# A change to a kernel

A Trainium2 kernel in Tile for eight cores. Each change is traced through the code before it is run; then its result is given, and at the end why.

## The inputs

From the reference program:

~~~python
D_MODEL = 1024
BATCH = 1
SEQ = 1024
DEPTH = 2
GRID_W = 64
CTX_LEN = 256
N_MIXERS = 4
MIX_CONV = 0
MIX_POOL = 1
MIX_MLA = 2
MIX_CHUNK = 3
BRANCH = D_MODEL
EPS = 1e-6
CONV_WIDTH = 31
POOL_WINDOWS = (2, 4, 8, 16)
POOL_GROUP = BRANCH // len(POOL_WINDOWS)
MLA_HEADS = D_MODEL // 128
MLA_NOPE = 128
MLA_ROPE = 64
MLA_V = 128
MLA_Q_RANK = 3 * D_MODEL // 8
MLA_KV_RANK = D_MODEL // 4
MLA_KVC = MLA_KV_RANK + MLA_ROPE
MLA_SCALE = (MLA_NOPE + MLA_ROPE) ** -0.5
ROPE_THETA = 10000.0
Q_BLOCK = 128
CHUNK = 128
CHUNK_GROUPS = 8
CHUNK_GC = BRANCH // CHUNK_GROUPS
kernel_name = 'hybrid_interleaved_diffusion_block'
_drawn_inputs = setup_float32
def setup_float32(seed: int = 0) -> dict:
    key = jax.random.key(0)
    ks = iter(jax.random.split(key, 40))
    def nrm(shape, s):
        return jax.random.normal(next(ks), shape, jnp.float32) * s
    nA, nB, nC, nD = (_n_layers_of(k) for k in range(N_MIXERS))
    D, E = D_MODEL, BRANCH
    HQK = MLA_HEADS * (MLA_NOPE + MLA_ROPE)
    HKV = MLA_HEADS * (MLA_NOPE + MLA_V)
    HV = MLA_HEADS * MLA_V
    return {
        'x': nrm((BATCH, SEQ, D), 1.0),
        'c': nrm((BATCH, D), 1.0),
        'ctx': nrm((BATCH, CTX_LEN, D), 1.0),
        'c_ctx': nrm((D,), 1.0),
        'norm_g': 1.0 + nrm((DEPTH, D), 0.05),
        'w_mod': nrm((DEPTH, D, 3 * D), 0.5 * D ** -0.5),
        'b_mod': nrm((DEPTH, 3 * D), 0.01),
        'cv_w_in': nrm((nA, D, 3 * E), D ** -0.5),
        'cv_dw': nrm((nA, CONV_WIDTH, E), CONV_WIDTH ** -0.5),
        'cv_db': nrm((nA, E), 0.01),
        'cv_ln_g': 1.0 + nrm((nA, E), 0.05),
        'cv_ln_b': nrm((nA, E), 0.01),
        'cv_w_out': nrm((nA, E, D), E ** -0.5),
        'pl_w_in': nrm((nB, D, 2 * E), D ** -0.5),
        'pl_w_grp': nrm((nB, len(POOL_WINDOWS), POOL_GROUP, POOL_GROUP), POOL_GROUP ** -0.5),
        'pl_scale': 1.0 + nrm((nB, E), 0.05),
        'pl_w_out': nrm((nB, E, D), E ** -0.5),
        'ml_w_in': nrm((nC, D, MLA_KVC + MLA_Q_RANK + HV), D ** -0.5),
        'ml_q_norm': 1.0 + nrm((nC, MLA_Q_RANK), 0.05),
        'ml_kv_norm': 1.0 + nrm((nC, MLA_KV_RANK), 0.05),
        'ml_w_uq': nrm((nC, MLA_Q_RANK, HQK), MLA_Q_RANK ** -0.5),
        'ml_w_ukv': nrm((nC, MLA_KV_RANK, HKV), MLA_KV_RANK ** -0.5),
        'ml_nope_norm': 1.0 + nrm((nC, 2, MLA_NOPE), 0.05),
        'ml_rope_norm': 1.0 + nrm((nC, 2, MLA_ROPE), 0.05),
        'ml_w_out': nrm((nC, HV, D), HV ** -0.5),
        'ch_w_in': nrm((nD, D, 3 * E), D ** -0.5),
        'ch_ln_g': 1.0 + nrm((nD, E), 0.05),
        'ch_ln_b': nrm((nD, E), 0.01),
        'ch_w_s': nrm((nD, CHUNK_GROUPS, CHUNK, CHUNK), CHUNK ** -0.5),
        'ch_b_s': 1.0 + nrm((nD, CHUNK, CHUNK_GROUPS), 0.05),
        'ch_w_out': nrm((nD, E, D), E ** -0.5),
    }
def setup_float32(seed=0):
    import zlib
    import numpy as np
    out = dict(_drawn_inputs(seed))
    spreads = {}
    factors = {'norm_g': 3.738,
     'b_mod': 6.801,
     'cv_db': 8.0,
     'cv_ln_g': 8.0,
     'cv_ln_b': 33.185,
     'pl_scale': 6.262}
    for name, (base, spread) in spreads.items():
        noise = np.random.default_rng([zlib.crc32(name.encode()), seed]).standard_normal(out[name].shape)
        drawn = base * np.exp(spread * noise) if base else spread * noise
        out[name] = jnp.asarray(drawn.astype(out[name].dtype))
    for name, factor in factors.items():
        out[name] = (out[name] * factor).astype(out[name].dtype)
    return out
def setup_inputs():
    return {k: jnp.asarray(v).astype(jnp.bfloat16) for k, v in setup_float32(0).items()}
~~~

## The kernel

This version passes the check below.

~~~python
import numpy as np
import ml_dtypes
import concourse.bass as bass
from concourse import mybir
from concourse.libnrt import PhysicalAddress, get_dma_mask_from_physical, logical_to_physical_core_id
BF = mybir.dt.bfloat16
F32 = mybir.dt.float32
ACT = mybir.ActivationFunctionType
ALU = mybir.AluOpType
AX = ("core_a", "core_b", "hbm")
EPS = 1e-6
P = 128
H = 144
def input_shard_spec():
    return {
        "x": (None, AX, None),
        "w_mod": (None, None, AX),
        "b_mod": (None, AX),
        "cv_dw": (None, None, AX),
        "cv_db": (None, AX),
    }
def _consts():
    bf = ml_dtypes.bfloat16
    cm = np.zeros((P, 256), np.float32)
    cm[:, :P] = np.eye(P)
    cm[np.arange(P), P + np.arange(P) % 32] = 1
    L = 1024
    tab = np.zeros((8, P, 544), np.float32)
    for core in range(8):
        t = core * P + np.arange(P)
        for g in range(4):
            h = 1 << g
            tab[core, :, g * P:(g + 1) * P] = 1.0 / (np.minimum(t + h, L) - np.maximum(t - h, 0))
        for w in range(2):
            i = core * P - 8 + 16 * w + np.arange(P)
            tab[core, :, 512 + w] = (i >= 0) & (i < L)
        for i in range(8):
            if core > 0:
                tab[core, (core - 1) * 16 + 8 + i, 514 + i] = 1
            if core < 7:
                tab[core, (core + 1) * 16 + i, 522 + i] = 1
    return cm.astype(bf), tab.reshape(8 * P, 544).astype(bf)
def kernel(tc, ins, outs):
    nc = tc.nc
    out = outs[0]
    cm_np, tab_np = _consts()
    cm_d = nc.inline_tensor(cm_np, name="cmask")
    tab_d = nc.inline_tensor(tab_np, name="ctab")
    G8 = [list(range(8))]
    V, S, T, PL = nc.vector, nc.scalar, nc.tensor, nc.gpsimd
    dma = nc.sync.dma_start
    dma2 = nc.scalar.dma_start
    pools = [tc.tile_pool(name="sb", bufs=1), tc.tile_pool(name="ps", bufs=8, space=bass.MemoryType.PSUM)]
    sb, pp = [p.__enter__() for p in pools]
    def st(shape, dt=BF, name=None, tag=None):
        return sb.tile(shape, dt, name=name, tag=tag or name)
    def ps(dt=F32, name="psb"):
        return pp.tile([P, 512 if dt == F32 else 1024], dt, name=name, tag="ps")
    def after(a, b, sync=False):
        cls = mybir.DependencyClass.Sync if sync else mybir.DependencyClass.NoSync
        tc.add_manual_dep(a.ins, b.ins.name, mybir.DependencyInfo(cls, mybir.DependencyReason.DATA), reason="order")
        return a
    vrc = st([8, P], BF, "vrc")
    vra = st([22, P], BF, "vra")
    cm = st([P, 256], BF, "cm")
    xo = st([P, 1024], BF, "xo")
    wm = [st([P, 8, 384], BF, f"wm{i}") for i in range(2)]
    wmr = [ins["w_mod"][i].rearrange("(k p) n -> p k n", p=P) for i in range(2)]
    dma(out=xo[:], in_=ins["x"][0])
    dma2(out=cm[:], in_=cm_d[:, :])
    dma(out=wm[0][:], in_=wmr[0])
    dma(out=vrc[:], in_=ins["c"][0].rearrange("(k p) -> k p", p=P))
    ident = cm[:, 0:P]
    mask = cm[:, P:P + 32]
    ones = st([P, P], BF, "ones")
    V.memset(ones[:], 1.0)
    onesf = st([P, P], F32, "onesf")
    PL.memset(onesf[:], 1.0)
    nhalf = st([P, 2], F32, "nhalf")
    V.memset(nhalf[:], -0.5)
    warm = st([P, 1], BF, "warm")
    S.activation(warm[:], ones[:, 0:1], ACT.Silu)
    dma(out=vra[0:16, :], in_=ins["norm_g"][:, :].rearrange("a (k p) -> (a k) p", p=P))
    dma(out=vra[16:22, :], in_=ins["b_mod"][:, :].rearrange("a (m p) -> (a m) p", p=P))
    xe = st([16, 1024], BF, "xe")
    pid = nc.sync.partition_id()
    w0 = st([P, 8, 3, P], BF, "w0")
    wi = ins["cv_w_in"][0].rearrange("(k p) n -> p k n", p=P)
    def load_w0(j):
        return dma(out=w0[:, :, j, :], in_=wi[:, :, bass.ds(pid * P + j * 1024, P)])
    load_w0(1)
    dma(out=xe[0:8, :], in_=ins["x"][0, 0:8, :])
    dma(out=xe[8:16, :], in_=ins["x"][0, 120:128, :])
    vrb = st([32, P], BF, "vrb")
    PL.memset(vrb[:], 0.0)
    dwr = st([31, P], BF, "dwr")
    dma(out=dwr[:], in_=ins["cv_dw"][0])
    dma(out=vrb[0:8, :], in_=ins["cv_ln_g"][0].rearrange("(k p) -> k p", p=P))
    dma(out=vrb[8:16, :], in_=ins["cv_ln_b"][0].rearrange("(k p) -> k p", p=P))
    dma(out=vrb[24:25, :], in_=ins["cv_db"][:, :])
    marks = st([P, 16], BF, "marks")
    nmark = [0]
    def mark():
        n = nmark[0]
        nmark[0] += 1
        return after(PL.memset(marks[0:1, n:n + 1], 0.0), cc.last_trigger)
    xg = [st([P, 8, 2, P], BF, f"xg{i}") for i in range(4)]
    modg = [st([P, 8, 3], F32, f"modg{i}") for i in range(2)]
    edg = st([P, 1024], BF, "edg")
    sgr = st([P, 8, H], BF, "sgr")
    yrx = st([P, 8, H + 4], BF, "yrx")
    V.memset(yrx[:], 1.0)
    yr = yrx[:, :, 2:H + 2]
    shared = xg + modg + [edg, sgr, yrx]
    ctx = tc.collective(replica_groups=G8, shared_outs=[t[:] for t in shared], sems=len(shared) + 4)
    cc = ctx.__enter__()
    sem = {id(t): s for t, s in zip(shared, cc.sems)}
    fsem = cc.sems[len(shared):]
    def gather(dst, src, pat):
        inc = cc.remote_dma_broadcast_einops(dst[:], src, remote_sem=sem[id(dst)], repeat=pat)
        cc.wait_inc(sem[id(dst)], inc, acquire=[dst[:]])
        return mark()
    def a2a(dst, src_tile):
        src = src_tile[:]
        src = bass.AP(src.tensor, src.offset, [list(src.ap[0]), [P, 8], [1, H]])
        view = dst[:, :, 2:H + 2] if dst is yrx else dst[:]
        inc = cc.remote_dma_broadcast_einops(view, src, remote_sem=sem[id(dst)],
                                             rearrange="R p S f -> S p R f")
        cc.wait_inc(sem[id(dst)], inc, acquire=[dst[:]])
        return mark()
    def spin(n, src, dep=None, w=512):
        pj = ps(F32, "pj")
        for _ in range(n):
            r = T.matmul(pj[:, 0:w], ident, src, start=True, stop=True)
            if dep is not None:
                after(r, dep)
        return r
    ss2 = st([P, 2], F32, "ss2")
    ssx = st([P, 1], F32, "ssx")
    junk = st([P, 512], BF, "junk")
    junk2 = st([P, 512], BF, "junk2")
    S.activation(junk[:], xo[:, 0:512], ACT.Square, scale=1.0 / 32, accum_out=ss2[:, 0:1])
    V.scalar_tensor_tensor(junk2[:], xo[:, 512:1024], 1.0 / 1024, xo[:, 512:1024], ALU.mult, ALU.mult, accum_out=ss2[:, 1:2])
    rx = st([P, 1], F32, "rx")
    rxo = V.scalar_tensor_tensor(rx[:], ss2[:, 0:1], EPS, ss2[:, 1:2], ALU.add, ALU.add)
    PL.tensor_tensor(rx[:], rx[:], nhalf[:, 0:1], ALU.pow)
    xh = st([P, 1024], BF, "xh")
    xs = st([P, 8, P], BF, "xs")
    xT = st([P, 8, H], BF, "xT")
    tpx = ps(BF, "tpx")
    pch = [None]
    def pc(r):
        if pch[0] is not None:
            after(r, pch[0])
        pch[0] = r
        return r
    def warmup(n, w):
        pj = ps(F32, "pj")
        for _ in range(n):
            pc(T.matmul(pj[:, 0:w], ident, xo[:, 0:w], start=True, stop=True))
    for k in range(8):
        t = T.transpose(tpx[:, k * P:(k + 1) * P], xo[:, k * P:(k + 1) * P], ident)
        if k == 0:
            after(t, rxo, True)
        pc(t)
    warmup(1, 256)
    def prep_x(i):
        c = slice(256 * i, 256 * i + 256)
        V.tensor_scalar(xh[:, c], xo[:, c], rx[:], None, ALU.mult)
        tp = ps(BF, "tp")
        for j in range(2):
            pc(T.transpose(tp[:, j * P:(j + 1) * P], xh[:, (2 * i + j) * P:(2 * i + j + 1) * P], ident))
        return tp
    def send_x(i, tp, dep=None):
        r = (S.copy if i == 1 else V.tensor_copy)(xs[:, 2 * i:2 * i + 2, :].rearrange("p k f -> p (k f)"), tp[:, 0:256])
        if dep is not None:
            after(r, dep, True)
        return gather(xg[i], xs[:, 2 * i:2 * i + 2, :], "R p k f -> S p R k f")
    cp0 = send_x(0, prep_x(0))
    warmup(1, 256)
    tv = ps(BF, "tv")
    pc(T.transpose(tv[:, 0:8], vrc[:, :], ident[0:8, 0:8]))
    vecc = st([P, 8], F32, "vecc")
    V.tensor_copy(vecc[:], tv[:, 0:8])
    tva = ps(BF, "tva")
    pc(T.transpose(tva[:, 0:22], vra[:, :], ident[0:22, 0:22]))
    sc_ = st([P, 8], BF, "silc")
    vec = st([P, 22], F32, "vec")
    V.tensor_copy(vec[:], tva[:, 0:22])
    silc = S.activation(sc_[:], vecc[:], ACT.Silu)
    after(S.copy(xT[:, :, 8:136], tpx[:, :].rearrange("p (k f) -> p k f", k=8)), silc)
    tp1 = prep_x(1)
    tp2 = prep_x(2)
    mods = [st([P, 3], F32, f"mods{i}") for i in range(2)]
    def mod(i, w, dep=None, vdep=None):
        pm = ps(F32, "pm")
        for m in range(3):
            for k in range(8):
                r = T.matmul(pm[:, 32 * m:32 * m + w], wm[i][:, k, m * P:(m + 1) * P], sc_[:, k:k + 1].broadcast_to([P, w]),
                             start=k == 0, stop=k == 7, skip_group_check=True)
                if dep is not None:
                    after(r, dep)
                else:
                    pc(r)
                    if m == 1 and k == 7:
                        pmm1 = r
        m = V.tensor_tensor(mods[i][:], pm[:, 0:96:32], vec[:, 16 + 3 * i:19 + 3 * i], ALU.add)
        if vdep is not None:
            after(m, vdep)
        gather(modg[i], mods[i][:], "R p m -> S p R m")
        return (r if dep is not None else pmm1), m
    def mod_vec(i, dep=None):
        A = st([P, 8], F32, f"A{i}")
        mg = modg[i][:].rearrange("p r m -> p (r m)")
        a = V.scalar_tensor_tensor(A[:], mg[:, 8:16], 1.0, vec[:, 8 * i:8 + 8 * i], ALU.add, ALU.mult)
        if dep is not None:
            after(a, dep)
        return A, mg[:, 0:8], mg[:, 16:24]
    pmm, modv = mod(0, 24)
    A0, sh0, gt0 = mod_vec(0)
    after(load_w0(0), pmm, True)
    tp3 = prep_x(3)
    send_x(1, tp1, modv)
    send_x(2, tp2, modv)
    cp3 = send_x(3, tp3, modv)
    gather(edg, xe[:], "R p f -> S (R p) f")
    after(load_w0(2), cp3, True)
    warmup(1, 512)
    pdw = ps(F32, "pdw")
    for p in range(4):
        for j in range(4):
            pc(T.matmul(pdw[32 * p:32 * p + 32, 8 * j:8 * j + 8], dwr[:, 32 * j:32 * j + 32], ident[0:31, p:32:4],
                        start=True, stop=True, tile_position=(0, 32 * p), skip_group_check=True))
    warmup(4, 512)
    lasttp = pch[0]
    after(dma(out=wm[1][:], in_=wmr[1]), cp3, True)
    tab = st([P, 544], BF, "tab")
    after(dma(out=tab[:], in_=tab_d[bass.ds(pid * P, P), :]), cp3, True)
    sel = tab[:, 514:530]
    wo0 = st([P, 8, 1024], BF, "wo0")
    wo1 = st([P, 8, 1024], BF, "wo1")
    wpl = st([P, 8, 2048], BF, "wpl")
    wgrp = st([P, 4, 2, 256], BF, "wgrp")
    plsb = st([P, 1024], BF, "plsb")
    wo0r = ins["cv_w_out"][0].rearrange("(k p) n -> p k n", p=P)
    wo1r = ins["pl_w_out"][0].rearrange("(k p) n -> p k n", p=P)
    wplr = ins["pl_w_in"][0].rearrange("(k p) n -> p k n", p=P)
    for hh in range(2):
        s4 = slice(4 * hh, 4 * hh + 4)
        after(dma(out=wo0[:, s4, :], in_=wo0r[:, s4, :]), cp3, True)
    after(dma(out=wpl[:, 0:2, 0:1024], in_=wplr[:, 0:2, 0:1024]), cp3, True)
    sh0b = st([P, 8], BF, "sh0b")
    V.tensor_copy(sh0b[:], sh0)
    w0s = st([P, 3, 8, P], BF, "w0s")
    def scale_w0(j, k0=0, k1=8, dep=None):
        for k in range(k0, k1):
            w = V.tensor_scalar(w0s[:, j, k, :], w0[:, k, j, :], A0[:, k:k + 1], None, ALU.mult)
            if j == 2:
                after(w, dep or bacp)
        return w
    bias0 = st([P, 3], F32, "bias0")
    scale_w0(1)
    lasts0 = scale_w0(0)
    onw = st([P, 512], BF, "onw")
    PL.memset(onw[:], 1.0)
    pin = [[ps(F32, "pin") for _ in range(2)] for _ in range(2)]
    def inproj(acc, j, h, i, last=True):
        r = None
        for kk in range(2):
            k = 2 * i + kk
            r = T.matmul(acc[:, :], w0s[:, j, k, :], xg[i][:, 4 * h:4 * h + 4, kk, :], start=k == 0, stop=last and k == 7)
        return r
    def inproj_h(h, i):
        inproj(pin[h][1], 1, h, i)
        r = inproj(pin[h][0], 0, h, i, False)
        if i == 3:
            r = T.matmul(pin[h][0][:, :], dba[:], onw[:], start=False, stop=True)
        return r
    pb0 = ps(F32, "pb0")
    def bias_mm(n, j, dep):
        for k in range(8):
            m = T.matmul(pb0[:, n:n + 1], w0[:, k, j, :], sh0b[:, k:k + 1], start=k == 0, stop=k == 7, skip_group_check=True)
            after(m, dep)
        return m
    for h in range(2):
        r = after(inproj(pin[h][1], 1, h, 0), lasttp)
    tvb = ps(BF, "tvb")
    after(T.transpose(tvb[:, 0:32], vrb[:, :], ident[0:32, 0:32]), r)
    pinb = bias_mm(0, 1, r)
    for h in range(2):
        pin0 = inproj(pin[h][0], 0, h, 0, False)
    pin1 = bias_mm(2, 0, pin0)
    for i in (1, 2):
        for h in range(2):
            inproj_h(h, i)
    V.tensor_scalar(bias0[:, 0:1], pb0[:, 0:1], 0.5, None, ALU.mult)
    V.tensor_copy(bias0[:, 2:3], pb0[:, 2:3])
    dba = st([P, P], BF, "dba")
    bacp = V.tensor_scalar(dba[:], ident, bias0[:, 2:3], None, ALU.mult)
    vecb = st([P, 32], F32, "vecb")
    V.tensor_copy(vecb[:], tvb[:, 0:32])
    lng, lnb, db = vecb[:, 0:8], vecb[:, 8:16], vecb[:, 24:25]
    dwt = st([P, 4, 8], BF, "dwt")
    S.copy(dwt[:].rearrange("p j q -> p (j q)"), pdw[:, 0:32])
    w4 = st([P, 4, 8, 32], BF, "w4")
    for j in range(4):
        after(V.tensor_tensor(w4[:, j], dwt[:, j, :].unsqueeze(2).broadcast_to([P, 8, 32]),
                              mask.unsqueeze(1).broadcast_to([P, 8, 32]), ALU.mult), lasts0)
    scale_w0(2, 0, 4)
    inproj_h(0, 3)
    lastb1 = inproj(pin[1][1], 1, 1, 3)
    YW = 1024 + 32
    y4 = st([P, 4, YW], BF, "y4")
    PL.memset(y4[:, :, 0:16], 0.0)
    PL.memset(y4[:, :, 1024:YW], 0.0)
    th = st([P, 1024], BF, "th")
    ygp = st([P, 4 + 1024 + 8], BF, "ygp")
    PL.memset(ygp[:, 0:4], 0.0)
    PL.memset(ygp[:, 1028:1036], 0.0)
    sgp = st([P, 1024 + 16], BF, "sgp")
    ycp = st([P, 1024 + 16], BF, "ycp")
    for t in (sgp, ycp):
        PL.memset(t[:, 0:8], 0.0)
        PL.memset(t[:, 1032:1040], 0.0)
    def glu(h):
        sl = slice(512 * h, 512 * h + 512)
        a = S.activation(th[:, sl], pin[h][1][:, :], ACT.Tanh, scale=0.5, bias=bias0[:, 0:1])
        d = V.scalar_tensor_tensor(ygp[:, 4 + 512 * h:516 + 512 * h], th[:, sl], 1.0, pin[h][0][:, :], ALU.add, ALU.mult)
        return a, d
    def rep_mm(acc, j, n0, off, n):
        for p in range(4):
            rows = slice(0, P) if n < 512 else slice(32 * j, 32 * j + 32)
            m = T.matmul(acc[32 * p:32 * p + 32, n0:n0 + n], ident[rows, 32 * j:32 * j + 32], ygp[rows, off + p:off + p + n],
                         start=True, stop=True, tile_position=(rows.start, 32 * p), skip_group_check=True)
            after(m, order[0])
        return m
    pgc = {}
    def gmm(h, ks, dep):
        if h not in pgc:
            pgc[h] = ps(F32, "pgc")
        for k in ks:
            m = T.matmul(pgc[h][:, :], w0s[:, 2, k, :], xg[k // 2][:, 4 * h:4 * h + 4, k % 2, :], start=k == 0, stop=k == 7)
            after(m, dep)
        return m
    def gact(h):
        return after(S.activation(sgp[:, 8 + 512 * h:520 + 512 * h], pgc[h][:, :], ACT.Silu, bias=bias0[:, 1:2]), lastcp)
    def evict(h, pys, plan, adep, vdep):
        for j in range(4):
            dst = y4[:, j, 12 + 512 * h:524 + 512 * h]
            if plan[j] == "A":
                adep = after(S.copy(dst, pys[j][:, :]), adep)
            else:
                vdep = after(V.tensor_copy(dst, pys[j][:, :]), vdep)
        return adep, vdep
    order = [gmm(0, range(2), lastb1)]
    _, lastd = glu(0)
    pys = [ps(F32, "py") for _ in range(4)]
    for j in range(4):
        lastrep = rep_mm(pys[j], j, 0, 1, 512)
    for kk in range(2):
        after(T.matmul(pin[1][0][:, :], w0s[:, 0, 6 + kk, :], xg[3][:, 4:8, kk, :], start=False, stop=False), lastrep)
    lastab = after(T.matmul(pin[1][0][:, :], dba[:], onw[:], start=False, stop=True), lastrep)
    bias_mm(1, 2, lastab)
    lasta, d1 = glu(1)
    lastcp, lastd = evict(0, pys, "AAAV", lasta, lastd)
    after(d1, lastd)
    order[0] = gmm(0, range(2, 3), lastab)
    order[0], _ = mod(1, 1, order[0], d1)
    pys = [ps(F32, "py") for _ in range(4)]
    for j in range(4):
        lastrep = rep_mm(pys[j], j, 0, 513, 512)
    lastcp, lastd = evict(1, pys, "VAVA", lastcp, d1)
    order[0] = lastrep
    for c0, cn in ((0, 480), (480, 272), (752, 272)):
        pc = ps(F32, "pc")
        for q in range(8):
            for j in range(4):
                lastc = T.matmul(pc[32 * j:32 * j + 32, 0:cn], w4[:, j, q, :], y4[:, j, c0 + 4 * q:c0 + 4 * q + cn],
                                 start=q == 0, stop=q == 7, tile_position=(0, 32 * j))
                after(lastc, order[0])
        if c0 == 0:
            py = ps(F32, "py")
            order[0] = lastc
            for j in range(4):
                order[0] = rep_mm(py, j, 4 * j, 1025, 4)
            lastd = after(V.tensor_copy(y4[:, :, 1036:1040], py[:, 0:16].rearrange("p (j c) -> p j c", j=4)), lastd)
            lastd = after(V.tensor_copy(bias0[:, 1:2], pb0[:, 1:2]), lastd)
            scale_w0(2, 4, 8, lastd)
        if c0 == 480:
            yev = V.tensor_scalar(ycp[:, 8 + c0:8 + c0 + cn], pc[:, 0:cn], 0.5, db, ALU.mult, ALU.add)
        else:
            S.activation(ycp[:, 8 + c0:8 + c0 + cn], pc[:, 0:cn], ACT.Identity, scale=0.5, bias=db)
    evm = a2a(yrx, ycp)
    gmm(0, range(3, 8), lastc)
    gact(0)
    g1m = gmm(1, range(4), lastc)
    gt1 = modg[1][:].rearrange("p r m -> p (r m)")[:, 16:24]
    dgt = st([P, 8, P], BF, "dgt")
    after(V.tensor_tensor(dgt[:], ident.unsqueeze(1).broadcast_to([P, 8, P]), gt1.unsqueeze(2).broadcast_to([P, 8, P]), ALU.mult), yev)
    gtb = st([P, 1024], BF, "gtb")
    idA, idB = ident, cm[:, 112:128]
    def gram(pq, src, k):
        a, b = src[:, k, 0:P], src[:, k, 16:H]
        T.matmul(pq[:, 0:P], a, a, start=k == 0, stop=k == 7, skip_group_check=True)
        return T.matmul(pq[:, P:H], b, src[:, k, P:H], start=False, stop=k == 7, skip_group_check=True)
    ids = st([P, P], BF, "ids")
    after(V.tensor_scalar(ids[:], ident, 1.0 / 1024, None, ALU.mult), lasts0)
    def diag_of(pq, dst, add):
        V.scalar_tensor_tensor(junk[:, P:H], pq[:, P:H], 1024 * add, ids[:, 112:128], ALU.add, ALU.mult, accum_out=dst[:, 1:2])
        V.scalar_tensor_tensor(junk[:, 0:P], pq[:, 0:P], 1024 * add, ids[:], ALU.add, ALU.mult, accum_out=dst[:, 0:1])
    val = st([P, 2], F32, "val")
    after(V.tensor_copy(val[:], tab[:, 512:514]), yev)
    drsb = []
    def spread(col, dt, name, dep=None, vdep=None, adep=None):
        d = st([P, H], dt, name)
        v = V.tensor_scalar(d[:, 0:P], idA, col[:, 0:1], None, ALU.mult)
        if vdep is not None:
            after(v, vdep)
        if adep is None:
            PL.tensor_scalar(d[:, P:H], idB, col[:, 1:2], None, ALU.mult)
        else:
            drsb.append(after(S.activation(d[:, P:H], idB, ACT.Copy, scale=col[:, 1:2]), adep))
        pb = ps(F32, "pb")
        r = T.matmul(pb[:, 0:H], (ones if dt == BF else onesf)[:], d[:], start=True, stop=True)
        if dep is not None:
            after(r, dep)
        return pb[:, 0:H], r
    pgr = ps(F32, "pgr")
    for r in range(8):
        m = T.matmul(pgr[:, 0:P + 1], yrx[:, r, 2:P + 2], yrx[:, r, 1:P + 2], start=r == 0, stop=r == 7, skip_group_check=True)
        after(m, g1m)
        lastgr = T.matmul(pgr[:, P + 1:H + 2], yrx[:, r, 18:H + 2], yrx[:, r, P + 2:H + 3], start=False, stop=r == 7,
                          skip_group_check=True)
    gmm(1, range(4, 8), lastgr)
    g1a = gact(1)
    mu = st([P, 2], F32, "mu")
    m2 = st([P, 2], F32, "m2")
    rs = st([P, 2], F32, "rs")
    V.tensor_scalar(mu[:], pgr[:, 0:H + 2:H + 1], 1.0 / 1024, None, ALU.mult)
    V.scalar_tensor_tensor(m2[:], mu[:], 1.0, mu[:], ALU.mult, ALU.mult)
    diag_of(pgr[:, 1:H + 1], rs, EPS)
    for w in range(2):
        eps = V.tensor_scalar(rs[:, w:w + 1], rs[:, w:w + 1], m2[:, w:w + 1], EPS, ALU.subtract, ALU.max)
    rsp = PL.tensor_tensor(rs[:], rs[:], nhalf[:], ALU.pow)
    evg = a2a(sgr, sgp)
    after(cc.last_trigger, rsp)
    gtcs = []
    pmu, pbm = spread(mu, BF, "dmu", None, eps)
    mub = st([P, H], BF, "mub")
    mubc = V.tensor_copy(mub[:], pmu)
    for h in range(2):
        pgt = ps(F32, "pgt")
        after(T.matmul(pgt[:, :], ones[:], dgt[:, 4 * h:4 * h + 4, :], start=True, stop=True), pbm)
        gtc = S.copy(gtb[:, 512 * h:512 * h + 512], pgt[:, :])
        gtcs.append(gtc)
    u = st([P, 8, H], BF, "u")
    def u_sub(q, E):
        s2 = slice(2 * q, 2 * q + 2)
        return E.tensor_tensor(u[:, s2], yr[:, s2], mub[:].unsqueeze(1).broadcast_to([P, 2, H]), ALU.subtract)
    prs, pbr = spread(rs, BF, "drs", None, mubc, g1a)
    u_sub(0, V)
    u_sub(1, V)
    after(u_sub(2, PL), evg)
    after(u_sub(3, PL), evg)
    for g in gtcs:
        after(g, drsb[0])
    rsb = st([P, H], BF, "rsb")
    rsc = V.tensor_copy(rsb[:], prs)
    ph = ps(F32, "ph")
    for k in range(8):
        m = T.matmul(ph[:, 16 * k:16 * k + 16], edg[:, k * P:(k + 1) * P], sel, start=True, stop=True)
        after(m, pbr)
    spin(4, w0s[:, 0, 0:4, :], pbr)
    z = st([P, 8, H], BF, "z")
    po = [ps(F32, "po") for _ in range(3)]
    def reg(banks, d, w):
        return banks[d // 3][:, (d % 3) * w:(d % 3 + 1) * w]
    vchain = [rsc]
    achain = [gtcs[-1]]
    def vc(x):
        vchain[0] = after(x, vchain[0])
        return x
    def ac(x):
        achain[0] = after(x, achain[0])
    def z_mult(q):
        s2 = slice(2 * q, 2 * q + 2)
        if q == 0:
            for k in range(2):
                vc(V.tensor_tensor(u[:, k, :], u[:, k, :], rsb[:], ALU.mult))
        else:
            vc(V.tensor_tensor(u[:, s2], u[:, s2], rsb[:].unsqueeze(1).broadcast_to([P, 2, H]), ALU.mult))
        if q % 2:
            for k in (2 * q, 2 * q + 1):
                vc(V.tensor_scalar(u[:, k, :], u[:, k, :], lng[:, k:k + 1], lnb[:, k:k + 1], ALU.mult, ALU.add))
            ac(S.activation(z[:, s2], u[:, s2], ACT.Silu))
        else:
            for k in (2 * q, 2 * q + 1):
                ac(S.activation(z[:, k, :], u[:, k, :], ACT.Silu, scale=lng[:, k:k + 1], bias=lnb[:, k:k + 1]))
    def z_gate(k0, k1):
        zl = V.tensor_tensor(z[:, k0:k1], z[:, k0:k1], sgr[:, k0:k1], ALU.mult)
        vc(zl)
        kd = [(k, d) for k in range(k0, k1) for d in range(8)]
        if k1 == 8:
            kd = [(k, d) for ds in ((0, 1, 2), (3, 4, 5), (6, 7)) for k in (6, 7) for d in ds]
        for k, d in kd:
            if 1:
                T.matmul(reg(po, d, H), wo0[:, k, d * P:(d + 1) * P], z[:, k, :], start=k == 0 and d % 3 == 0, stop=k == 7,
                         skip_group_check=True)
        return zl
    z_mult(0)
    z_mult(1)
    z_gate(0, 1)
    z_gate(1, 2)
    z_mult(2)
    z_gate(2, 4)
    z_mult(3)
    z_gate(4, 6)
    zl = z_gate(6, 8)
    A1, sh1, _ = mod_vec(1, zl)
    x1a = st([P, 8, H], BF, "x1a")
    x1n = st([P, 8, P + 4], BF, "x1n")
    after(V.tensor_copy(x1n[:, :, P:P + 1], sh1.unsqueeze(2)), zl)
    ph3 = ph[:, 0:P].rearrange("p (k f) -> p k f", k=8)
    after(V.tensor_copy(xT[:, :, 0:8], ph3[:, :, 0:8]), zl)
    xtc = after(V.tensor_copy(xT[:, :, 136:144], ph3[:, :, 8:16]), zl)
    after(dma(out=wgrp[:], in_=ins["pl_w_grp"][0].rearrange("g (c p) n -> p g c n", p=P)), evm, True)
    after(dma(out=plsb[:], in_=ins["pl_scale"][:, :].broadcast_to([P, 1024])), evm, True)
    for hh, k0, k1, dep in ((0, 2, 3, evm), (0, 3, 4, evg), (0, 4, 8, evg), (1, 0, 4, evg), (1, 4, 8, evg)):
        after(dma(out=wpl[:, k0:k1, 1024 * hh:1024 * hh + 1024], in_=wplr[:, k0:k1, 1024 * hh:1024 * hh + 1024]), dep, True)
    after(dma(out=wo1[:, 4:8, :], in_=wo1r[:, 4:8, :]), evg, True)
    for hh in range(2):
        c5 = slice(512 * hh, 512 * hh + 512)
        after(dma(out=wo1[:, 0:4, c5], in_=wo1r[:, 0:4, c5]), evg, True)
    for g in range(4):
        after(V.tensor_tensor(wgrp[:, g], wgrp[:, g], plsb[:, 256 * g:256 * g + 256].unsqueeze(1).broadcast_to([P, 2, 256]),
                              ALU.mult), xtc)
    x1t = st([P, 8, H], BF, "x1t")
    GW = P + 1
    pv = {g: ps(F32, "pv") for g in (1, 3, 2, 0)}
    pr = ps(F32, "pr")
    def v_mm(g, ks):
        for k in ks:
            for n in range(2):
                c = 2 * g + n
                m = T.matmul(pv[g][:, n * H:(n + 1) * H], wpl[:, k, c * P:(c + 1) * P], x1a[:, k, :],
                             start=k == 0 and n == 0, stop=k == 7, skip_group_check=True)
        return m
    for d in range(8):
        V.scalar_tensor_tensor(x1t[:, d, :], reg(po, d, H), gt0[:, d:d + 1], xT[:, d, :], ALU.mult, ALU.add)
        S.activation(x1a[:, d, :], x1t[:, d, :], ACT.Copy, scale=A1[:, d:d + 1])
        gram(pr, x1t, d)
        if d >= 5:
            for g in (1, 3, 2, 0):
                v_mm(g, (d - 5,))
    for g in (1, 3, 2, 0):
        v_mm(g, (3,))
    x1r = st([P, 1024], BF, "x1r")
    r1 = st([P, 2], F32, "r1")
    diag_of(pr, r1, EPS)
    V.tensor_scalar(r1[:, 1:2], r1[:, 1:2], EPS, None, ALU.max)
    PL.tensor_tensor(r1[:], r1[:], nhalf[:], ALU.pow)
    dr1 = st([P, H], BF, "dr1")
    V.tensor_scalar(dr1[:, 0:P], idA, r1[:, 0:1], val[:, 0:1], ALU.mult, ALU.mult)
    V.tensor_scalar(dr1[:, P:H], idB, r1[:, 1:2], val[:, 1:2], ALU.mult, ALU.mult)
    v_mm(1, range(4, 8))
    lastv = v_mm(3, range(4, 8))
    pb1 = ps(F32, "pb1")
    after(T.matmul(pb1[:, 0:H], ones[:], dr1[:], start=True, stop=True), lastv)
    r1b = st([P, H], BF, "r1b")
    V.tensor_copy(r1b[:], pb1[:, 0:H])
    for g in (2, 0):
        v_mm(g, range(4, 8))
    bias1 = st([P, 8], F32, "bias1")
    sg1 = st([P, 8, P], BF, "sg1")
    vt = st([P, 8, H], BF, "vt")
    vr = st([P, 8, H], BF, "vr")
    s_a = st([P, 8, H], BF, "s_a")
    s_b = st([P, 8, H], BF, "s_b")
    pd = st([P, 8, P], BF, "pd")
    def v_evict(g):
        t2 = slice(2 * g, 2 * g + 2)
        S.copy(vr[:, t2], pv[g][:, 0:2 * H].rearrange("p (n f) -> p n f", n=2))
        V.tensor_tensor(vt[:, t2], vr[:, t2],
                        r1b[:].unsqueeze(1).broadcast_to([P, 2, H]), ALU.mult)
    def pooled(g):
        t2 = slice(2 * g, 2 * g + 2)
        E = PL if g == 1 else V
        cur, lo, hi, sh = vt, 0, H, 1
        nxt = s_a
        for lev in range(g + 1):
            a = 1 if lev == 0 else sh // 2
            b = 0 if lev == 0 else sh // 2
            lo2, hi2 = lo + a, hi - b
            E.tensor_tensor(nxt[:, t2, lo2:hi2], cur[:, t2, lo2 - a:hi2 - a], cur[:, t2, lo2 + b:hi2 + b], ALU.add)
            cur, nxt = nxt, (s_b if nxt is s_a else s_a)
            lo, hi, sh = lo2, hi2, sh * 2
        E.tensor_tensor(nxt[:, t2, 8:136], cur[:, t2, 8:136],
                        tab[:, g * P:(g + 1) * P].unsqueeze(1).broadcast_to([P, 2, P]), ALU.mult)
        E.tensor_tensor(pd[:, t2], nxt[:, t2, 8:136], vt[:, t2, 8:136], ALU.subtract)
    for hh in range(4):
        s2 = slice(2 * hh, 2 * hh + 2)
        V.tensor_tensor(x1n[:, s2, 0:P], x1a[:, s2, 8:136], r1b[:, 8:136].unsqueeze(1).broadcast_to([P, 2, P]), ALU.mult)
    v_evict(1)
    pooled(1)
    def gate_mm(pq, g, n, dep=None):
        c = 2 * g + n
        for k in range(8):
            r = T.matmul(pq[:, n * GW:(n + 1) * GW], wpl[:, k, 1024 + c * P:1024 + (c + 1) * P], x1n[:, k, 0:GW],
                         start=k == 0, stop=k == 7, skip_group_check=True)
            if dep is not None:
                after(r, dep)
        return r
    def gate_act(pq, g, n0=0, n1=2):
        pq3 = pq[:, 0:2 * GW].rearrange("p (n f) -> p n f", n=2)
        S.copy(bias1[:, 2 * g + n0:2 * g + n1].unsqueeze(2), pq3[:, n0:n1, P:P + 1])
        for n in range(n0, n1):
            c = 2 * g + n
            S.activation(sg1[:, c, :], pq3[:, n, 0:P], ACT.Silu, bias=bias1[:, c:c + 1])
    for g in (3, 2, 1):
        pq = ps(F32, "pq")
        for n in range(2):
            lastq = gate_mm(pq, g, n)
        gate_act(pq, g)
    pq = ps(F32, "pq")
    lastq = gate_mm(pq, 0, 0, lastq)
    pqx = ps(F32, "pq")
    gate_act(pq, 0, 0, 1)
    v_evict(3)
    pooled(3)
    v_evict(2)
    v_evict(0)
    pooled(2)
    pooled(0)
    y1 = st([P, 8, P], BF, "y1")
    def grp(g, dep):
        pw = ps(F32, "pw")
        for n in range(2):
            for c in range(2):
                r = T.matmul(pw[:, n * P:(n + 1) * P], wgrp[:, g, c, n * P:(n + 1) * P], pd[:, 2 * g + c, :],
                             start=c == 0, stop=c == 1, skip_group_check=True)
                after(r, dep)
        for a, b in ((0, 1), (1, 2)) if g == 0 else ((0, 2),):
            t2 = slice(2 * g + a, 2 * g + b)
            V.tensor_tensor(y1[:, t2], pw[:, P * a:P * b].rearrange("p (n f) -> p n f", n=b - a), sg1[:, t2], ALU.mult)
        return r
    lastq = grp(2, grp(3, lastq))
    lastq = gate_mm(pqx, 0, 1, lastq)
    gate_act(pqx, 0, 1, 2)
    lastq = grp(0, grp(1, lastq))
    fs = st([P, 1024], BF, "fs")
    og = st([P, 1024], BF, "og")
    groups = ((0, 1), (2, 3), (4, 5), (6, 7))
    pf = [ps(F32, "pf") for _ in range(4)]
    KA, KB = (6, 7, 4, 5), (2, 3, 0, 1)
    prev = [lastq]
    def out_mm(q, ks):
        c = slice(256 * q, 256 * q + 256)
        ptr = ps(BF, "ptr")
        for d in (2 * q, 2 * q + 1):
            prev[0] = after(T.transpose(ptr[:, (d % 2) * P:(d % 2 + 1) * P], x1t[:, d, 8:136], ident), prev[0])
        S.copy(x1r[:, c], ptr[:, 0:256])
        for k in ks:
            r = T.matmul(pf[q][:, 0:256], y1[:, k, :], wo1[:, k, c], start=k == 6, stop=k == 1)
            if prev[0] is not None:
                after(r, prev[0])
            prev[0] = r
        if 1 in ks:
            o = V.tensor_tensor(og[:, c], pf[q][:, 0:256], gtb[:, c], ALU.mult)
            if lastf:
                after(o, lastf[-1])
            lastf.append(V.tensor_tensor(fs[:, c], og[:, c], x1r[:, c], ALU.add))
    lastf = []
    out_mm(0, KA + KB)
    out_mm(1, KA + KB)
    out_mm(2, KA + KB)
    out_mm(3, KA + KB)
    orow = out[0].rearrange("(r p) n -> p r n", p=P)
    def slot(q, r0, r1):
        ds = groups[q]
        return xg[min(q, 3)][:, r0:r1, ds[0] % 2:ds[0] % 2 + len(ds)].rearrange("p r k f -> p r (k f)")
    for arm in tc.SwitchCoreId([mybir.EngineType.Pool, mybir.EngineType.SP]):
        me = arm.logical % 8
        base = arm.logical - me
        def phys(r):
            return logical_to_physical_core_id(base + r, arm.node_id_4, trn_type="TRN2")
        masks = [get_dma_mask_from_physical(phys(r), phys(0)) for r in range(8)]
        pa = PhysicalAddress.from_phys(phys(0), node_id=arm.node_id_4)
        for q, ds in enumerate(groups):
            c = slice(P * ds[0], P * (ds[-1] + 1))
            if me:
                cc.remote_dma(slot(q, me, me + 1)[:, 0], fs[:, c], remote_sem=fsem[q],
                              pid=pa.pnc, routing_id=pa.rid, dma_engine_mask=masks[me])
            else:
                cc.wait_inc(fsem[q], sum(bin(m).count("1") for m in masks[1:]), acquire=[slot(q, 0, 8)])
        if not me:
            def own(c):
                dma(out=out[0, 0:P, c], in_=fs[:, c])
            def others(q):
                ds = groups[q]
                dma(out=orow[:, 1:8, P * ds[0]:P * (ds[-1] + 1)], in_=slot(q, 1, 8))
            own(slice(0, 512))
            others(0)
            others(1)
            own(slice(512, 1024))
            others(2)
            others(3)
    ctx.__exit__(None, None, None)
    for p in reversed(pools):
        p.__exit__(None, None, None)
~~~

## The check

Each version is built for the chip and then run in the instruction-level simulator with its race detector on. The run must end, and the outputs must be finite and agree with the reference within bounds. A version can fail by a data race, a semaphore race, a deadlock, NaN or inf, wrong values, a read of memory that it has not written, or a refusal by the build. The simulator fills memory that was never written with NaN and refuses most reads of bytes that still belong to an earlier tile. Tile gives a tile its slot at its first write; tiles of one tag take their slots in the order in which the code first writes them, while other ready work may be reordered; a deadlock over slots is found when the kernel is built.

## Change 1, to the kernel above

~~~diff
--- before.py
+++ after.py
@@ -98,6 +98,7 @@
     dma(out=vrb[0:8, :], in_=ins["cv_ln_g"][0].rearrange("(k p) -> k p", p=P))
     dma(out=vrb[8:16, :], in_=ins["cv_ln_b"][0].rearrange("(k p) -> k p", p=P))
     dma(out=vrb[24:25, :], in_=ins["cv_db"][:, :])
+    dma(out=vrb[16:24, :], in_=ins["pl_scale"][0].rearrange("(k p) -> k p", p=P))
     marks = st([P, 16], BF, "marks")
     nmark = [0]
     def mark():
@@ -241,28 +242,22 @@
     wo1 = st([P, 8, 1024], BF, "wo1")
     wpl = st([P, 8, 2048], BF, "wpl")
     wgrp = st([P, 4, 2, 256], BF, "wgrp")
-    plsb = st([P, 1024], BF, "plsb")
     wo0r = ins["cv_w_out"][0].rearrange("(k p) n -> p k n", p=P)
     wo1r = ins["pl_w_out"][0].rearrange("(k p) n -> p k n", p=P)
     wplr = ins["pl_w_in"][0].rearrange("(k p) n -> p k n", p=P)
-    for hh in range(2):
-        s4 = slice(4 * hh, 4 * hh + 4)
-        after(dma(out=wo0[:, s4, :], in_=wo0r[:, s4, :]), cp3, True)
-    after(dma(out=wpl[:, 0:2, 0:1024], in_=wplr[:, 0:2, 0:1024]), cp3, True)
+    for k0, k1 in ((0, 4), (4, 6)):
+        after(dma(out=wo0[:, k0:k1, :], in_=wo0r[:, k0:k1, :]), cp3, True)
+    after(dma(out=wpl[:, 0:1, 0:1024], in_=wplr[:, 0:1, 0:1024]), cp3, True)
     sh0b = st([P, 8], BF, "sh0b")
     V.tensor_copy(sh0b[:], sh0)
     w0s = st([P, 3, 8, P], BF, "w0s")
-    def scale_w0(j, k0=0, k1=8, dep=None):
+    def scale_w0(j, k0=0, k1=8):
         for k in range(k0, k1):
-            w = V.tensor_scalar(w0s[:, j, k, :], w0[:, k, j, :], A0[:, k:k + 1], None, ALU.mult)
-            if j == 2:
-                after(w, dep or bacp)
+            w = (PL if j == 2 else V).tensor_scalar(w0s[:, j, k, :], w0[:, k, j, :], A0[:, k:k + 1], None, ALU.mult)
         return w
     bias0 = st([P, 3], F32, "bias0")
     scale_w0(1)
     lasts0 = scale_w0(0)
-    onw = st([P, 512], BF, "onw")
-    PL.memset(onw[:], 1.0)
     pin = [[ps(F32, "pin") for _ in range(2)] for _ in range(2)]
     def inproj(acc, j, h, i, last=True):
         r = None
@@ -272,10 +267,7 @@
         return r
     def inproj_h(h, i):
         inproj(pin[h][1], 1, h, i)
-        r = inproj(pin[h][0], 0, h, i, False)
-        if i == 3:
-            r = T.matmul(pin[h][0][:, :], dba[:], onw[:], start=False, stop=True)
-        return r
+        return inproj(pin[h][0], 0, h, i)
     pb0 = ps(F32, "pb0")
     def bias_mm(n, j, dep):
         for k in range(8):
@@ -290,25 +282,23 @@
     for h in range(2):
         pin0 = inproj(pin[h][0], 0, h, 0, False)
     pin1 = bias_mm(2, 0, pin0)
-    for i in (1, 2):
-        for h in range(2):
-            inproj_h(h, i)
+    for h in range(2):
+        inproj_h(h, 1)
+    inproj_h(0, 2)
+    lasta0 = inproj_h(0, 3)
+    for i in (2, 3):
+        lastb1 = after(inproj(pin[1][1], 1, 1, i), lasta0)
     V.tensor_scalar(bias0[:, 0:1], pb0[:, 0:1], 0.5, None, ALU.mult)
     V.tensor_copy(bias0[:, 2:3], pb0[:, 2:3])
-    dba = st([P, P], BF, "dba")
-    bacp = V.tensor_scalar(dba[:], ident, bias0[:, 2:3], None, ALU.mult)
     vecb = st([P, 32], F32, "vecb")
     V.tensor_copy(vecb[:], tvb[:, 0:32])
-    lng, lnb, db = vecb[:, 0:8], vecb[:, 8:16], vecb[:, 24:25]
+    lng, lnb, pls, db = vecb[:, 0:8], vecb[:, 8:16], vecb[:, 16:24], vecb[:, 24:25]
     dwt = st([P, 4, 8], BF, "dwt")
     S.copy(dwt[:].rearrange("p j q -> p (j q)"), pdw[:, 0:32])
     w4 = st([P, 4, 8, 32], BF, "w4")
     for j in range(4):
         after(V.tensor_tensor(w4[:, j], dwt[:, j, :].unsqueeze(2).broadcast_to([P, 8, 32]),
                               mask.unsqueeze(1).broadcast_to([P, 8, 32]), ALU.mult), lasts0)
-    scale_w0(2, 0, 4)
-    inproj_h(0, 3)
-    lastb1 = inproj(pin[1][1], 1, 1, 3)
     YW = 1024 + 32
     y4 = st([P, 4, YW], BF, "y4")
     PL.memset(y4[:, :, 0:16], 0.0)
@@ -322,11 +312,17 @@
     for t in (sgp, ycp):
         PL.memset(t[:, 0:8], 0.0)
         PL.memset(t[:, 1032:1040], 0.0)
-    def glu(h):
+    scale_w0(2)
+    def glu_t(h):
         sl = slice(512 * h, 512 * h + 512)
-        a = S.activation(th[:, sl], pin[h][1][:, :], ACT.Tanh, scale=0.5, bias=bias0[:, 0:1])
-        d = V.scalar_tensor_tensor(ygp[:, 4 + 512 * h:516 + 512 * h], th[:, sl], 1.0, pin[h][0][:, :], ALU.add, ALU.mult)
-        return a, d
+        return S.activation(th[:, sl], pin[h][1][:, :], ACT.Tanh, scale=0.5, bias=bias0[:, 0:1])
+    def glu_d(h, dep=None):
+        sl = slice(512 * h, 512 * h + 512)
+        t = V.tensor_scalar(th[:, sl], th[:, sl], 1.0, None, ALU.add)
+        if dep is not None:
+            after(t, dep)
+        return after(V.scalar_tensor_tensor(ygp[:, 4 + 512 * h:516 + 512 * h], pin[h][0][:, :], bias0[:, 2:3], th[:, sl],
+                                            ALU.add, ALU.mult), t)
     def rep_mm(acc, j, n0, off, n):
         for p in range(4):
             rows = slice(0, P) if n < 512 else slice(32 * j, 32 * j + 32)
@@ -352,25 +348,20 @@
             else:
                 vdep = after(V.tensor_copy(dst, pys[j][:, :]), vdep)
         return adep, vdep
-    order = [gmm(0, range(2), lastb1)]
-    _, lastd = glu(0)
+    order = [lastb1]
+    glu_t(0)
+    lastd = glu_d(0)
     pys = [ps(F32, "py") for _ in range(4)]
     for j in range(4):
         lastrep = rep_mm(pys[j], j, 0, 1, 512)
-    for kk in range(2):
-        after(T.matmul(pin[1][0][:, :], w0s[:, 0, 6 + kk, :], xg[3][:, 4:8, kk, :], start=False, stop=False), lastrep)
-    lastab = after(T.matmul(pin[1][0][:, :], dba[:], onw[:], start=False, stop=True), lastrep)
+    for i in (2, 3):
+        lastab = after(inproj(pin[1][0], 0, 1, i), lastrep)
     bias_mm(1, 2, lastab)
-    lasta, d1 = glu(1)
-    lastcp, lastd = evict(0, pys, "AAAV", lasta, lastd)
-    after(d1, lastd)
-    order[0] = gmm(0, range(2, 3), lastab)
-    order[0], _ = mod(1, 1, order[0], d1)
-    pys = [ps(F32, "py") for _ in range(4)]
-    for j in range(4):
-        lastrep = rep_mm(pys[j], j, 0, 513, 512)
-    lastcp, lastd = evict(1, pys, "VAVA", lastcp, d1)
-    order[0] = lastrep
+    lasta = glu_t(1)
+    lastcp, lastd = evict(0, pys, "AVAV", lasta, lastd)
+    d1 = glu_d(1, lastd)
+    order[0], _ = mod(1, 1, lastab, d1)
+    order[0] = gmm(0, range(1), order[0])
     for c0, cn in ((0, 480), (480, 272), (752, 272)):
         pc = ps(F32, "pc")
         for q in range(8):
@@ -378,22 +369,28 @@
                 lastc = T.matmul(pc[32 * j:32 * j + 32, 0:cn], w4[:, j, q, :], y4[:, j, c0 + 4 * q:c0 + 4 * q + cn],
                                  start=q == 0, stop=q == 7, tile_position=(0, 32 * j))
                 after(lastc, order[0])
+            if c0 == 0 and q == 2:
+                order[0] = lastc
+                pys = [ps(F32, "py") for _ in range(4)]
+                for j in range(4):
+                    lastrep = rep_mm(pys[j], j, 0, 513, 512)
+                lastcp, lastd = evict(1, pys, "VAVA", lastcp, d1)
+                order[0] = lastrep
         if c0 == 0:
             py = ps(F32, "py")
-            order[0] = lastc
+            order[0] = gmm(0, range(1, 2), lastc)
             for j in range(4):
                 order[0] = rep_mm(py, j, 4 * j, 1025, 4)
             lastd = after(V.tensor_copy(y4[:, :, 1036:1040], py[:, 0:16].rearrange("p (j c) -> p j c", j=4)), lastd)
             lastd = after(V.tensor_copy(bias0[:, 1:2], pb0[:, 1:2]), lastd)
-            scale_w0(2, 4, 8, lastd)
         if c0 == 480:
             yev = V.tensor_scalar(ycp[:, 8 + c0:8 + c0 + cn], pc[:, 0:cn], 0.5, db, ALU.mult, ALU.add)
         else:
             S.activation(ycp[:, 8 + c0:8 + c0 + cn], pc[:, 0:cn], ACT.Identity, scale=0.5, bias=db)
     evm = a2a(yrx, ycp)
-    gmm(0, range(3, 8), lastc)
+    gmm(0, range(2, 8), lastc)
     gact(0)
-    g1m = gmm(1, range(4), lastc)
+    g1m = gmm(1, range(3), lastc)
     gt1 = modg[1][:].rearrange("p r m -> p (r m)")[:, 16:24]
     dgt = st([P, 8, P], BF, "dgt")
     after(V.tensor_tensor(dgt[:], ident.unsqueeze(1).broadcast_to([P, 8, P]), gt1.unsqueeze(2).broadcast_to([P, 8, P]), ALU.mult), yev)
@@ -431,8 +428,7 @@
         after(m, g1m)
         lastgr = T.matmul(pgr[:, P + 1:H + 2], yrx[:, r, 18:H + 2], yrx[:, r, P + 2:H + 3], start=False, stop=r == 7,
                           skip_group_check=True)
-    gmm(1, range(4, 8), lastgr)
-    g1a = gact(1)
+    g1m = gmm(1, range(3, 8), lastgr)
     mu = st([P, 2], F32, "mu")
     m2 = st([P, 2], F32, "m2")
     rs = st([P, 2], F32, "rs")
@@ -442,8 +438,6 @@
     for w in range(2):
         eps = V.tensor_scalar(rs[:, w:w + 1], rs[:, w:w + 1], m2[:, w:w + 1], EPS, ALU.subtract, ALU.max)
     rsp = PL.tensor_tensor(rs[:], rs[:], nhalf[:], ALU.pow)
-    evg = a2a(sgr, sgp)
-    after(cc.last_trigger, rsp)
     gtcs = []
     pmu, pbm = spread(mu, BF, "dmu", None, eps)
     mub = st([P, H], BF, "mub")
@@ -451,19 +445,19 @@
     for h in range(2):
         pgt = ps(F32, "pgt")
         after(T.matmul(pgt[:, :], ones[:], dgt[:, 4 * h:4 * h + 4, :], start=True, stop=True), pbm)
-        gtc = S.copy(gtb[:, 512 * h:512 * h + 512], pgt[:, :])
-        gtcs.append(gtc)
+        gtcs.append(pgt)
     u = st([P, 8, H], BF, "u")
     def u_sub(q, E):
         s2 = slice(2 * q, 2 * q + 2)
         return E.tensor_tensor(u[:, s2], yr[:, s2], mub[:].unsqueeze(1).broadcast_to([P, 2, H]), ALU.subtract)
-    prs, pbr = spread(rs, BF, "drs", None, mubc, g1a)
+    prs, pbr = spread(rs, BF, "drs", None, mubc, yev)
+    g1a = after(gact(1), drsb[0])
+    evg = a2a(sgr, sgp)
+    after(cc.last_trigger, rsp)
     u_sub(0, V)
     u_sub(1, V)
     after(u_sub(2, PL), evg)
     after(u_sub(3, PL), evg)
-    for g in gtcs:
-        after(g, drsb[0])
     rsb = st([P, H], BF, "rsb")
     rsc = V.tensor_copy(rsb[:], prs)
     ph = ps(F32, "ph")
@@ -476,7 +470,7 @@
     def reg(banks, d, w):
         return banks[d // 3][:, (d % 3) * w:(d % 3 + 1) * w]
     vchain = [rsc]
-    achain = [gtcs[-1]]
+    achain = [g1a]
     def vc(x):
         vchain[0] = after(x, vchain[0])
         return x
@@ -516,6 +510,8 @@
     z_mult(3)
     z_gate(4, 6)
     zl = z_gate(6, 8)
+    for h in range(2):
+        ac(S.copy(gtb[:, 512 * h:512 * h + 512], gtcs[h][:, :]))
     A1, sh1, _ = mod_vec(1, zl)
     x1a = st([P, 8, H], BF, "x1a")
     x1n = st([P, 8, P + 4], BF, "x1n")
@@ -523,17 +519,14 @@
     ph3 = ph[:, 0:P].rearrange("p (k f) -> p k f", k=8)
     after(V.tensor_copy(xT[:, :, 0:8], ph3[:, :, 0:8]), zl)
     xtc = after(V.tensor_copy(xT[:, :, 136:144], ph3[:, :, 8:16]), zl)
+    after(dma(out=wo0[:, 6:8, :], in_=wo0r[:, 6:8, :]), evm, True)
     after(dma(out=wgrp[:], in_=ins["pl_w_grp"][0].rearrange("g (c p) n -> p g c n", p=P)), evm, True)
-    after(dma(out=plsb[:], in_=ins["pl_scale"][:, :].broadcast_to([P, 1024])), evm, True)
-    for hh, k0, k1, dep in ((0, 2, 3, evm), (0, 3, 4, evg), (0, 4, 8, evg), (1, 0, 4, evg), (1, 4, 8, evg)):
+    for hh, k0, k1, dep in ((0, 1, 2, evm), (0, 2, 4, evg), (0, 4, 8, evg), (1, 0, 4, evg), (1, 4, 8, evg)):
         after(dma(out=wpl[:, k0:k1, 1024 * hh:1024 * hh + 1024], in_=wplr[:, k0:k1, 1024 * hh:1024 * hh + 1024]), dep, True)
     after(dma(out=wo1[:, 4:8, :], in_=wo1r[:, 4:8, :]), evg, True)
     for hh in range(2):
         c5 = slice(512 * hh, 512 * hh + 512)
         after(dma(out=wo1[:, 0:4, c5], in_=wo1r[:, 0:4, c5]), evg, True)
-    for g in range(4):
-        after(V.tensor_tensor(wgrp[:, g], wgrp[:, g], plsb[:, 256 * g:256 * g + 256].unsqueeze(1).broadcast_to([P, 2, 256]),
-                              ALU.mult), xtc)
     x1t = st([P, 8, H], BF, "x1t")
     GW = P + 1
     pv = {g: ps(F32, "pv") for g in (1, 3, 2, 0)}
@@ -639,9 +632,9 @@
                 r = T.matmul(pw[:, n * P:(n + 1) * P], wgrp[:, g, c, n * P:(n + 1) * P], pd[:, 2 * g + c, :],
                              start=c == 0, stop=c == 1, skip_group_check=True)
                 after(r, dep)
-        for a, b in ((0, 1), (1, 2)) if g == 0 else ((0, 2),):
-            t2 = slice(2 * g + a, 2 * g + b)
-            V.tensor_tensor(y1[:, t2], pw[:, P * a:P * b].rearrange("p (n f) -> p n f", n=b - a), sg1[:, t2], ALU.mult)
+        for n in range(2):
+            c = 2 * g + n
+            V.scalar_tensor_tensor(y1[:, c, :], pw[:, n * P:(n + 1) * P], pls[:, c:c + 1], sg1[:, c, :], ALU.mult, ALU.mult)
         return r
     lastq = grp(2, grp(3, lastq))
     lastq = gate_mm(pqx, 0, 1, lastq)
~~~

### Trace

1. Hunks in order, no judgement.
- `vrb[16:24, :]` gains a load from `pl_scale`.
- `plsb` goes. The early `wo0` loads become k 0:4 and 4:6. The early `wpl` load becomes k 0:1.
- `scale_w0(2)` moves to `PL`, in a single call. `onw` and `dba` go.
- The `pin` matmuls are regrouped. `pls` is a new slice of `vecb`.
- `glu` splits into `glu_t` and `glu_d`, with the bias as a scalar operand.
- `rep_mm` and `evict` for half 1 move inside the conv loop at q == 2. The `gmm` ranges are recut.
- `gact(1)` and the `sgr` exchange come after `spread(rs)`. The `gtb` copies come after `z_gate(6, 8)`, so two `pgt` banks live longer.
- `wo0[:, 6:8]` and wpl k 1:2, 2:4 are loaded late. The `wgrp` scaling goes.
- `grp` multiplies by `pls`.

2. Does `vrb` hold the scale before it is transposed? `PL.memset(vrb[:], 0.0)` precedes the new DMA, which fills rows 16..23 with 8 x 128 = 1024 values. `T.transpose(tvb[:, 0:32], vrb[:, :], ...)` comes later, then `vecb`, so `pls[:, c]` holds channel 128c + p. In `grp`, output chunk c = 2g + n has channel 256g + 128n + p on partition p. The old `plsb[:, 256g:256g+256]` scaled the same channel, on the weight columns. The indices agree. The new operation has one PSUM tensor (`pw`), `sg1` in SBUF and an fp32 [P, 1] scalar, which VectorE can take.

3. Does each `pin` accumulator get k = 0..7 exactly once? All four get i = 0, then i = 1 through `inproj_h(h, 1)`. `pin[0][*]` gets i = 2 and 3 through `inproj_h`. `pin[1][1]` gets 2 and 3 in the `lasta0` loop, and `pin[1][0]` gets 2 and 3 after `lastrep`. Start comes at k = 0 and stop at k = 7, with no second start in those banks.

4. Is the new gate arithmetic the same? `th` becomes tanh + 1, then (`pin` + `bias0[:, 2:3]`) * `th`. The old form added the bias through `dba` and multiplied by (th + 1), so only one bf16 rounding differs. The halving remains in the `ycp` step. `bias0[:, 2:3]` is written before `glu_d(0)`. The in-place `th` update reads and writes the same addresses, so no shifted overlap arises.

5. `scale_w0(2)` on Pool: `w0`, `A0` and `w0s` are all in SBUF, so Pool's lack of PSUM access does not matter. It waits for `load_w0(2)`, which waits for `cp3`, an earlier Pool memset. The `modg[0]` and `edg` sends are also earlier in the code, so nothing circles. The first `gmm` comes later and covers k = 0, 1, 2..7 for half 0 and 0..2, 3..7 for half 1.

6. PSUM slots up to the conv, 8 in the tag. At the first `py`, `pb0` and `pin[1][0..1]` are live once `glu_d(0)` has drained half 0. With four `pys` that is 7, and `pm` is the eighth. `pgc[0]` needs one release. `evict(0)` waits for `glu_t(1)`, `glu_d(0)` and the banks, and `pin[1][1]` was finished before the replication, so a slot comes free. In the conv, `pb0`, `pgc[0]`, `pc` and four `pys` make 7, with `pm` possibly still held for 8. The later `py` and the next `pc` wait for evictions that depend on earlier work only.

7. Can c0 = 0 run before half 1 of `y4`? It reads at most column 28 + 480 = 508, exclusive. `evict(0)` wrote 12..523 and the memset covers 0..15. `evict(1)` writes 524..1035, which is outside that range. At q = 2 the chain is conv, then rep, then conv, with no back edge. For c0 = 480 the reads reach 480 + 28 + 272 = 780, after `evict(1)`. The last pass, c0 = 752, reaches 1052; columns 1036..1039 come from `py`, the rest from the memset.

8. Longer-lived `pgt`: after `prs` the first writes are `ph`, `pj` and three `po`. Two `pgt`, `prs`, `ph`, `pj` and three `po` make exactly 8. Later, `pr` and four `pv` need `po[0]` drained after d = 2, and the first `pv` is at d = 5. The `gtb` copies follow the z activations in `achain`, and the `x1a` copies do not feed them. There is no cycle. `g1a` follows `drsb[0]`, which needs `rs` and `yev`; neither needs `gact(1)`.

9. Every split weight now needs its writer found before its first reader. `wpl` half 0: k 0:1 early, then 1:2, 2:4, 4:8. Half 1: 0:4, 4:8. All of them stand before the first `v_mm`, so `wpl` is covered.

10. `wo0`: the early loop is `for k0, k1 in ((0, 4), (4, 6))`, so k = 6 and 7 are not written there. The readers are in `z_gate`: `T.matmul(reg(po, d, H), wo0[:, k, d * P:(d + 1) * P], z[:, k, :], ...)`. First trip `z_gate(0, 1)` reads k = 0, a middle trip `z_gate(4, 6)` reads 4 and 5, and the last is `zl = z_gate(6, 8)`, with k in (6, 7) and d = 0..7. All but the last read written bytes.

11. Where does the load of k = 6, 7 stand? `after(dma(out=wo0[:, 6:8, :], in_=wo0r[:, 6:8, :]), evm, True)` comes after `zl = z_gate(6, 8)`, after `mod_vec(1, zl)` and after `xtc`. Could `evm` pull it ahead? The manual edge only makes it wait for `evm`, the Pool memset ordered after the trigger of the exchange. Tile tracks hazards as instructions are traced: here the matmuls read first and the DMA writes later, so the edge is write-after-read and holds the DMA behind the 16 matmuls. The late `wpl` loads escape this because their readers come later still.

12. What do the matmuls read? `wo0` has its own tag in a one-slot pool, and no other statement writes k = 6 or 7. Those 2 x 1024 bf16 per partition have never been written and hold the NaN fill. Every `po` region sums k = 7, so unless the read is stopped there, all of `x1t` becomes NaN.

13. Weighing: the slot and ordering questions close, so the build has no cycle to find. No unordered pair was found, since the late DMA is ordered, only on the wrong side. The certain fault, on every schedule, is the read of `wo0[:, 6:8]` before its only write. NaN downstream is its consequence, and the unwritten read comes first. The forecast is a failure as a read of memory never written, with NaN as the alternative label.

Verdict before the run: it reads memory that it has not written, or goes out of bounds (chance of passing: 3 in 100).

### Result

The version read memory that it had not written, or went out of bounds.

~~~text
concourse.bass_interp.WorkerFailure: Worker process crashed during simulation: 1 (exit code 1), 2 (exit code 1), 3 (exit code 1), 4 (exit code 1), 5 (exit code 1), 6 (exit code 1), 7 (exit code 1), 8 (exit code 1)
Worker 1 raised RuntimeError: Attempt to read data for sbuf tensor wo0_282 (id: 44) accessed memory that's uninitialized
(The other workers' errors are in this exception's `raised`, and on stderr.)
~~~

## Trying a fix

Steps 10 to 12 found this fault. The message names `wo0_282`, the tile `wo0`, and calls its bytes uninitialized: they are k = 6 and 7, read by `z_gate(6, 8)` ahead of the load traced after it. All 8 workers crashed alike.

~~~diff
--- before.py
+++ after.py
@@ -389,4 +389,5 @@
             S.activation(ycp[:, 8 + c0:8 + c0 + cn], pc[:, 0:cn], ACT.Identity, scale=0.5, bias=db)
     evm = a2a(yrx, ycp)
+    after(dma(out=wo0[:, 6:8, :], in_=wo0r[:, 6:8, :]), evm, True)
     gmm(0, range(2, 8), lastc)
     gact(0)
@@ -520,5 +521,4 @@
     after(V.tensor_copy(xT[:, :, 0:8], ph3[:, :, 0:8]), zl)
     xtc = after(V.tensor_copy(xT[:, :, 136:144], ph3[:, :, 8:16]), zl)
-    after(dma(out=wo0[:, 6:8, :], in_=wo0r[:, 6:8, :]), evm, True)
     after(dma(out=wgrp[:], in_=ins["pl_w_grp"][0].rearrange("g (c p) n -> p g c n", p=P)), evm, True)
     for hh, k0, k1, dep in ((0, 1, 2, evm), (0, 2, 4, evg), (0, 4, 8, evg), (1, 0, 4, evg), (1, 4, 8, evg)):
~~~

The load still waits for `evm`, but now stands before all 16 matmuls on k = 6 and 7, so Tile makes them wait for it. No tile, slot or semaphore is added, and `evm` depends on no `z_gate` work, so no cycle arises. The other split weights are written before their readers. A second fault behind the first, in the late `pgt` copies or the recut accumulation, remains possible but was not found. Chance of passing: 90 in 100.

The patched version passed the check.

The run confirms that the load placed ahead of its readers is enough to pass; on a chip it was not run. The patch cures the fault, keeps the deferral behind `evm`, and takes back no other part of the change. The first try says "All 8 workers crashed alike": the exit code is the same for 8, but the printed error text is that of worker 1. No other place needs mending. The recut `gmm` ranges and late `pgt` copies passed only together with the rest.

## Why change 1 failed

The deciding rule is Tile's tracking of hazards in traced order: a write traced after a read waits for that read and cannot supply it. Before the change, the two early trips over `s4` loaded all eight rows of `wo0` ahead of every `z_gate`, so each matmul had its producer.

A chip (not run) would be harmed: it would multiply whatever SBUF held there into every `po` region, giving wrong values without an error.

The trace in hindsight. The deciding steps 10 to 12 hold: the readers, the late writer and the direction of the hazard.

Step 4 is false where it says that only one bf16 rounding differs. Two do: the bias is no longer rounded to bf16 through `dba`, and tanh + 1 is now rounded to bf16 in `th`. Step 8 overstates where it says that `pr` and four `pv` need `po[0]` drained: once the two `pgt`, `prs`, `ph` and `pj` are released, three `po`, `pr` and four `pv` make 8 and fit. Neither slip touches the forecast.

The patched version keeps the bank order, the conv split, the Pool scaling and the `pls` factor, so the doubts of steps 2 to 9 are settled in the simulator only, and for the whole rather than hunk by hunk.

To carry over. When a load is split and part of it deferred, find for each slice the writer that stands in the code before the first reader; a manual dependency on an earlier event delays a load but never places it ahead of readers already traced.
